# A change to a kernel

A Trainium2 kernel in raw Bass. Each change is traced through the code before it is run; then its result is given, and at the end why.

## The inputs

From the reference program:

~~~python
D_MODEL = 1024
BATCH = 1
SEQ = 256
DEPTH = 2
CTX_LEN = 256
GRID_W = 64
N_MOD = 9
D_FF = 2816
NORM_EPS = 1e-6
RWKV_HEAD = 64
D_RWKV = 3 * D_MODEL // 4
RWKV_HEADS = D_RWKV // RWKV_HEAD
DECAY_RANK = 64
ICLR_RANK = 64
GATE_RANK = 128
DECAY_SCALE = 0.606531
GN_EPS = 64e-5
D_FOURIER = D_MODEL // 4
FOURIER_GROUPS = 4
FOURIER_GROUP = D_FOURIER // FOURIER_GROUPS
D_A_IN = 3 * D_RWKV + DECAY_RANK + ICLR_RANK + GATE_RANK
D_EVEN_IN = D_A_IN + D_FOURIER
D_MIX_EVEN = D_RWKV + D_FOURIER
D_CONV = 3 * D_MODEL // 4
CONV_WIDTH = 31
POOL_WIDTHS = (2, 4, 8, 16)
D_POOL = D_MODEL // 4
POOL_GROUP = D_POOL // len(POOL_WIDTHS)
D_ODD_IN = 2 * D_CONV + D_POOL
D_MIX_ODD = D_CONV + D_POOL
HEAD_DIM = 64
ATTN_GROUPS = ((128, 1), (512, 4), (2048, 16))
N_GROUPS = len(ATTN_GROUPS)
HEADS_PER_GROUP = 6
N_ATTN_HEADS = N_GROUPS * HEADS_PER_GROUP
ATTN_WIDTH = N_ATTN_HEADS * HEAD_DIM
ATTN_OUT_WIDTH = HEADS_PER_GROUP * HEAD_DIM
NUM_BUCKETS = 32
MAX_DISTANCE = 2048
def setup_inputs(seed=0):
    out = dict(first_inputs(seed))
    for name, value in second_inputs(seed + 1).items():
        if name != "x":
            out[name + "_2"] = value
    return out
def setup_inputs(seed=0):
    import zlib
    import numpy as np
    out = dict(_drawn_inputs(seed))
    spreads = {}
    factors = {'ctx': 3.959,
     'c_ctx': 5.756,
     'e_k_k': 7.526,
     'e_gn_w': 7.342,
     'e_gn_b': 28.0,
     'o_conv_b': 8.0,
     'o_cnorm_g': 6.131,
     'o_pool_scale': 4.365,
     'rel_bias_2': 8.0,
     'b_in_2': 8.0}
    for name, (base, spread) in spreads.items():
        noise = np.random.default_rng([zlib.crc32(name.encode()), seed]).standard_normal(out[name].shape)
        drawn = base * np.exp(spread * noise) if base else spread * noise
        out[name] = __import__('jax').numpy.asarray(drawn.astype(out[name].dtype))
    for name, factor in factors.items():
        out[name] = (out[name] * factor).astype(out[name].dtype)
    return out
~~~

## The kernel

This version passes the check below. Parts that the changes do not touch are left out, as marked.

~~~python
from contextlib import ExitStack, contextmanager
import numpy as np
import concourse.bass as bass
from concourse import mybir
F32 = mybir.dt.float32
ALU = mybir.AluOpType
ACT = mybir.ActivationFunctionType
AX_X = mybir.AxisListType.X
P = 128
D = 1024
KD = D // P
SEQ = 256
DFF = 2816
KF = DFF // P
RW = 768
KR = RW // P
NMOD = 9
DS = 0.606531
GN_EPS = 64e-5
CONVW = 31
POOLW = (2, 4, 8, 16)
LAT = SEQ // P
BOTH_TILES = range(6, 19)
HEADS = 6
GROUPS = ((128, 1), (512, 4), (2048, 16))
RET_H = 4
ALPHA = 4 ** 0.25
NEG = -1.0e30
RING = 4
SLOT = 2048
DOWN_SLOT = 11 * P
STREAM = []
ADA_TILES = 72
ADA_PAIRS = 2 * ADA_TILES // 2
ADA_RING = 4
ADA_FIRST = 8
ADA_SHIFT = ADA_FIRST // 2
ADA_ORDER = tuple(range(KD, 2 * KD)) + tuple(range(KD)) + tuple(range(2 * KD, 2 * ADA_TILES))
ADA_DOWN = 6
def _ffn(name, gate_up, up, down, l):
    return [(name + "_gu", 22, 1, "quarters", gate_up, l, up), (name + "_down", 16, 2, "down", down, l, 0)]
def _seven(name, gate_up, up, down, l):
    return [(name + "_gu", 22, 1, "quarters", gate_up, l, up), (name + "_down", 12, 3, "quarters_down", down, l, 0)]
SEVEN = ("f2_0", "f1_1", "f2_1", "fx_0", "fx_1")
STREAM += _ffn("f1_0", "ffn1_w_gu", DFF, "ffn1_w_down", 0)
STREAM += [("e_in", 11, 1, "cols", "e_w_in", 0, 0), ("e_out", 4, 1, "cols", "e_w_out", 0, 0)]
STREAM += _seven("f2_0", "ffn2_w_gu", DFF, "ffn2_w_down", 0) + _seven("f1_1", "ffn1_w_gu", DFF, "ffn1_w_down", 1)
STREAM += [("o_in", 6, 1, "pair", "o_w_in", 0, RW), ("o_q", 1, 1, "cols", "o_w_in", 0, 2 * RW),
           ("o_out", 4, 1, "cols", "o_w_out", 0, 0)]
STREAM += _seven("f2_1", "ffn2_w_gu", DFF, "ffn2_w_down", 1)
for _l in range(2):
    STREAM += [(f"qk_a{_l}", 9, 1, "quarters_cols", "w_in_2", _l, 0), (f"v_a{_l}", 5, 1, "quarters_cols", "w_in_2", _l, 2304),
               (f"qk_r{_l}", 8, 1, "quarters_cols", "w_in_2", _l, 3456), (f"v_r{_l}", 8, 1, "cols", "w_in_2", _l, 5504),
               (f"g_r{_l}", 8, 1, "quarters_cols", "w_in_2", _l, 7552), (f"gate{_l}", 8, 1, "quarters_cols", "w_in_2", _l, 9600),
               (f"ap{_l}", 4, 1, "flat", "w_attn_proj_2", _l, 0), (f"rp{_l}", 8, 1, "tall", "w_ret_proj_2", _l, 0),
               (f"out{_l}", 4, 1, "cols", "w_out_2", _l, 0)]
    STREAM += _seven(f"fx_{_l}", "w_ffn_gate_2", "w_ffn_up_2", "w_ffn_down_2", _l)
WEIGHTS = ("ffn1_w_gu", "ffn1_w_down", "ffn2_w_gu", "ffn2_w_down", "e_w_in", "e_w_out", "o_w_in", "o_w_out",
           "w_in_2", "w_attn_proj_2", "w_ret_proj_2", "w_out_2", "w_ffn_gate_2", "w_ffn_up_2", "w_ffn_down_2")
SLOT_USED = {"cols": SLOT, "pair": SLOT, "down": DOWN_SLOT, "tall": SLOT, "flat": 3 * 256, "quarters": SLOT, "quarters_cols": SLOT,
             "quarters_down": SLOT}
class Stage:
    pass
def place_stages():
    table, slot, group = {}, 0, 0
    for name, slots, per_group, cut, matrix, layer, col in STREAM:
        st = Stage()
        st.slots, st.per_group, st.cut, st.matrix, st.layer, st.col = slots, per_group, cut, matrix, layer, col
        st.first, st.group = slot, group
        table[name] = st
        slot, group = slot + slots, group + slots // per_group
    return table
ST = place_stages()
VEC = {}
_at = 0
for _name, _n in [("ada_b", 2 * 144), ("norm_g", 2 * 48), ("final_g", KD), ("mu", 20), ("w0", 12),
                  ("a0", 12), ("k_k", 6), ("k_a", 6), ("r_k", 6), ("gn_w", 6), ("gn_b", 6), ("conv_w", 6 * CONVW),
                  ("conv_b", 6), ("cnorm_g", 6), ("pool_scale", 2), ("b_in", 2 * 66), ("ln", 2 * 4 * KD),
                  ("eps6", 1), ("eps5", 1), ("gneps", 1), ("cond", 2 * KD)]:
    VEC[_name] = (_at, _n)
    _at += _n
NVEC = _at
class Steps:
    def __init__(self, known):
        self.known, self.found, self.count, self.open = known, {}, {}, {}
        self.sems = {}
    def step(self, name):
        engine = name.split(".")[0]
        assert name not in self.found, name
        self.count[engine] = self.count.get(engine, 0) + 1
        self.found[name] = [self.count[engine], 0]
        if engine in self.open:
            self.open[engine].append(name)
        return self.sems[engine], 1
    def past(self, name, i=0):
        if self.known is None:
            return self.sems[name.split(".")[0]], 1
        at, per = self.known[name]
        return self.sems[name.split(".")[0]], (at + per * i if per else at)
    @contextmanager
    def loop(self, eng, engine, turns):
        start = self.count.get(engine, 0)
        self.open[engine] = []
        with eng.Fori(0, turns) as i:
            yield i
        per = self.count.get(engine, 0) - start
        for name in self.open.pop(engine):
            self.found[name][1] = per
        self.count[engine] = start + per * turns
class Slot:
    def __init__(self, st, i, j):
        self.i = i
        self.l = RING * i + j
        self.n = st.first + j + RING * i
        self.pos = (st.first + j) % RING
        self.turn = (st.first + j) // RING + i
        g = j // st.per_group
        self.group = st.group + g + (RING // st.per_group) * i
        self.par = (st.group + g) % 2
        self.opens = j % st.per_group == 0
        self.closes = j % st.per_group == st.per_group - 1
        self.half = j % st.per_group
        self.item = g + (RING // st.per_group) * i
def program(nc, A, known):
    S = Steps(known)
    step, past = S.step, S.past
    with ExitStack() as ctx:
        def sb(name, *shape):
            return ctx.enter_context(nc.sbuf_tensor(name, [P, *shape], F32))
        def sem(name):
            return ctx.enter_context(nc.semaphore(name))
        ring = sb("ring", RING, SLOT)
        h = sb("h", 2, KD, SEQ)
        y = sb("y", 2, KD, SEQ)
# ... lines 135 to 147 left out
        ps = ctx.enter_context(nc.psum_tensor("ps", [P, 8, 512], F32))
# ... lines 149 to 159 left out
        def V(name, k=0, n=1):
            at = VEC[name][0]
            if isinstance(k, int):
                return vec[:, at + k:at + k + n]
            return vec[:, bass.ds(k + at, n)]
        for e in ("pe", "dve", "act", "pool"):
            S.sems[e] = sem(f"{e}_step")
        cond_in = sem("cond_in")
        ada_landed = [sem(f"ada{k}_landed") for k in range(ADA_RING)]
        shift_landed = [sem(f"shift{k}_landed") for k in range(ADA_SHIFT)]
        wide_summed = sem("wide_weights_summed")
        landed = [sem(f"slot{k}_landed") for k in range(RING)]
# ... lines 172 to 215 left out
        def hidden_tile(l):
            return l // 2 + 11 * (l % 2)
        def pairs_of(s, name):
            return (4, 0) if name.endswith("_gu") else (min(4, 11 - 4 * s.half), 4 * s.half)
        def quarter(s, i, n=4):
            return ring[:, s.pos, 512 * i:512 * i + n * P]
        def summed_at(s, name):
            return 34 * SEVEN.index(name.rsplit("_", 1)[0]) + (22 if name.endswith("_down") else 0) + s.l + 1
        BEFORE = {"n1": "f1_0_down", "n2": "e_out", "n3": "f2_0_down", "n4": "f1_1_down", "n5": "o_out", "n6": "f2_1_down"}
        def updated(name, g):
            return ST[name].group + g + 3
        def squares_of(name):
            return (y[:, 0:2], 1) if name == "n1" else (squares.unsqueeze(1), 2)
        PROJECTIONS = {"qk_a": (0, 0), "v_a": (9, None), "qk_r": (14, 18), "g_r": (22, 34), "gate": (30, 50)}
        def stage_of(name):
            return name[:-1], int(name[-1])
        def projected_at(s, name):
            base, l = stage_of(name)
            return 38 * l + PROJECTIONS[base][0] + s.l + 1
        def bias_at(s, name):
            base, l = stage_of(name)
            return 66 * l + PROJECTIONS[base][1] + 2 * s.l
        def projection_sums(s, name):
            return (late_sums if name[0] == "g" else early_sums)[:, s.n % 2]
        def projection_quads(s, name):
            return (late_quads if name[0] == "g" else early_quads)[:, s.n % 2]
        def quarters_bank(s):
            return ps[:, 2 * s.par:2 * s.par + 2, :].rearrange("p a b -> p (a b)").rearrange("p (a t) -> p a t", t=P)
        def seven_slots(name):
            return [(s, name + part) for part in ("_gu", "_down") for s in slots_flat(name + part)]
        def released(name):
            return ST[name].group + 2
# ... lines 248 to 304 left out
        CONV_PE = 2
        CONV_DVE = KR - CONV_PE
# ... lines 307 to 315 left out
        quads = take(2, 8, P)
        ada_shifts = arena[:, 0:ADA_SHIFT * 2 * D].rearrange("p (n c d) -> p n c d", n=ADA_SHIFT, c=2)
        cursor[0] = KF * 512
        wide_in_sums = take(4, 4, SEQ)
        wide_sums = take(2, 4, 512)
        wide_quads = take(2, 8, SEQ)
        ada_ring = take(ADA_RING, 2, D)
        cond = take(2, D)
        ada_products = take(2, D)
        cursor[0] = 0
        qk_a = take(18, SEQ)
        v_a = take(2, 1280)
        qk_r = take(16, SEQ)
        v_r = take(2, 2048)
        g_r = take(16, SEQ)
        gates = take(16, SEQ)
        brow = take(1280 + 2048)
        strip = take(18, SEQ)
        scratch_at = cursor[0]
        sc_sb = take(2, 3 * SEQ)
        pt_sb = take(6, P)
        a_m, a_nm, a_l, a_rl = take(2), take(2), take(2), take(2)
        rot_a, rot_b = take(2, SEQ), take(2, SEQ)
        cursor[0] = scratch_at
        st_sb = take(2, SEQ)
        o_sb = take(4, SEQ)
        o_sq = take(4, SEQ)
        o_rs = take(SEQ)
        cursor[0] = 15360
        early_sums, early_quads, row_steps = take(2, 4, 512), take(2, 4, P), take(5, P)
        cursor[0] = 0
        late_sums, late_quads = take(2, 4, 512), take(2, 4, P)
        h_sums = y[:, 0].rearrange("p k t -> p (k t)").rearrange("p (i j t) -> p i j t", i=4, j=4)
        y_a = h[:, 1, 0:6, :].rearrange("p a b -> p (a b)")[:, 0:3 * SEQ].rearrange("p (a b) -> p a b", a=3)
        rope = h[:, 1, 6:8, :]
        decay = y[:, 1].rearrange("p (h m) t -> p h m t", m=2)
        def tile_of(s, m, n=SEQ):
            return ps[:, s.par, m * SEQ:(m + 1) * SEQ] if n == SEQ else ps[:, 2 * s.par + m, 0:n]
        def tiles_of(s):
            return ps[:, s.par, :].rearrange("p (m t) -> p m t", m=2)
        def seg2(bank, n=1):
            return ps[:, bank, :].rearrange("p (s t) -> p s t", s=2)
        shift_rows = sg[:].rearrange("p a b -> p (a b)")
        dist_bias = pt_sb.rearrange("p a b -> p (a b)")[:, 0:512]
        strips = bass.AP(A["scratch"].tensor, 255, [[511, P], [P * 512, 18], [1, SEQ]])
        UNITS = 2 * KR
        LEVELS = 6
        ORDER = ((2, 3, 0, 1), (3, 2, 1, 0))
        FIRST, SECOND = slice(0, 64), slice(64, P)
        def unit(u):
            return 0 <= u < UNITS
        def sides(u):
            return (FIRST, SECOND) if u % 2 == 0 else (SECOND, FIRST)
        def readout_of(p):
            t = KR - 1 if p == UNITS + 1 else (p - 4) // 2 if p % 2 == 0 else -1
            return t if 0 <= t < KR else None
        QT = [(hd, qt) for hd in range(HEADS) for qt in range(2)]
        HALVES = 32
        def attention_at(i):
            due = lambda n: n // 2 if n % 2 == 0 and 0 <= n < 2 * len(QT) else None
            return due(i), due(i - 3), due(i - 5)
        def retention_at(i):
            return [(i - at) // 6 if (i - at) % 6 == 0 and 0 <= (i - at) // 6 < RET_H else None for at in (1, 3, 4, 5, 6, 7)]
        CONV_BANKS = (2, 3)
        CONV_ORDER = (0, 1, 4, 5, 2, 3)
        def landed_by(name, s):
            return 16 * (s.turn + 1)
        def ada_turn(pair):
            return (pair if pair < ADA_SHIFT else pair - ADA_SHIFT) // ADA_RING
        def wide_bank(s):
            return ps[:, 4 * s.par:4 * s.par + 4, :].rearrange("p a b -> p (a b)").rearrange("p (a t) -> p a t", t=SEQ)
        def ada_sum_of(n):
            return n + min(n + 1, 5 * KD)
        block = ctx.enter_context(nc.Block())
        @block.sync
        def _(sp):
            sp.dma_start(h[:], A["x"]).then_inc(x_in, 16)
            for name, *_rest in STREAM:
                used = SLOT_USED[ST[name].cut]
                for s in slots(sp, "sp", name, peel=(name == "f1_0_gu")):
                    if name == "f1_0_gu" and isinstance(s.n, int) and 0 < s.n < RING:
                        sp.wait_ge(shift_landed[ADA_SHIFT - 1], 16)
                    if not (isinstance(s.n, int) and s.n < RING):
                        sp.wait_ge(slots_used, s.n - (RING - 1))
                    sp.dma_start(ring[:, s.pos, 0:used],
                                 A[f"w_{name}"][bass.ds(s.l, 1)].rearrange("a p c -> p (a c)")).then_inc(landed[s.pos], 16)
            for k in range(0, KD, 2):
                sp.wait_ge(*past(f"act.final{k + 1}"))
                sp.dma_start(A["out"][:, k:k + 2], h[:, 0, k:k + 2]).then_inc(out_done, 16)
            sp.wait_ge(out_done, 16 * KD // 2)
        @block.gpsimd
        def _(pool):
            pool.dma_start(cond.rearrange("p a b -> p (a b)"), A["cond"].to_broadcast([P, 2 * D])).then_inc(cond_in, 16)
            pool.dma_start(vec[:], A["vec"]).then_inc(vec_in, 16)
            for n in range(ADA_RING):
                pool.dma_start(ada_ring[:, n], A["ada_t"][n]).then_inc(ada_landed[n], 16)
            for n in range(ADA_SHIFT):
                pool.dma_start(ada_shifts[:, n], A["ada_t"][ADA_SHIFT + n]).then_inc(shift_landed[n], 16)
            for n in range(2 * ADA_SHIFT, ADA_PAIRS):
                last_of = n - ADA_RING if n - ADA_RING >= 2 * ADA_SHIFT else n - ADA_RING - ADA_SHIFT
                pool.wait_ge(*past(f"dve.ada_sum{ada_sum_of(2 * last_of + 1)}"))
                pool.dma_start(ada_ring[:, n % ADA_RING], A["ada_t"][n]).then_inc(ada_landed[n % ADA_RING], 16)
            pool.wait_ge(psum_free, released("e_in"))
            pool.dma_start(masks, A["masks"]).then_inc(even_in, 16)
            pool.dma_start(dft, A["dft"]).then_inc(even_in, 16)
            nc.gpsimd.memset(shift_pad, 0.0).then_inc(*step("pool.pad_zero"))
            pool.dma_start(ups, A["ups"][0]).then_inc(ups_in, 16)
            pool.wait_ge(psum_free, released("e_out"))
            nc.gpsimd.memset(t_inv, 0.0).then_inc(*step("pool.t_zero"))
            pool.wait_ge(even_in, 32)
            def level_of(u, lev):
                mask = level_mask[:, u % 2, lev].unsqueeze(1).to_broadcast([P, 8, 64])
                nc.gpsimd.tensor_tensor(am[:, lev % 2].rearrange("p h c t -> p (h c) t"),
                                        n_own[:, u % 2].rearrange("p h c t -> p (h c) t"), mask,
                                        ALU.mult).then_inc(*step(f"pool.am{u}_{lev}"))
            for p in range(-1, UNITS):
                if unit(p):
                    for lev in range(2, LEVELS):
                        pool.wait_ge(*past(f"pe.x{p}_{lev - 2}"))
                        if lev == 2:
                            pool.wait_ge(*past(f"dve.tt{p}_0"))
                        level_of(p, lev)
                if unit(p + 1):
                    if (p + 1) % 2 == 0 and p > 0:
                        pool.wait_ge(*past(f"pe.up{(p + 1) // 2}"))
                        pool.dma_start(ups, A["ups"][(p + 1) // 2 + 1]).then_inc(ups_in, 16)
                    elif p == -1:
                        pool.wait_ge(*past("pe.up0"))
                        pool.dma_start(ups, A["ups"][1]).then_inc(ups_in, 16)
                    if unit(p):
                        pool.wait_ge(*past(f"pe.x{p}_{LEVELS - 2}"))
                    pool.wait_ge(*past(f"act.n_own{p + 1}"))
                    level_of(p + 1, 0)
                    if unit(p):
                        pool.wait_ge(*past(f"pe.x{p}_{LEVELS - 1}"))
                    level_of(p + 1, 1)
            pool.wait_ge(ups_in, 16 * (KR + 1))
            taps_made = [0]
            def two_taps():
                i = 2 * taps_made[0]
                if i < CONV_PE * CONVW:
                    at = VEC["conv_w"][0] + CONV_DVE * CONVW + i
                    nc.gpsimd.tensor_tensor(taps[:, i:i + 2], ident[:].unsqueeze(1).to_broadcast([P, 2, P]),
                                            vec[:, at:at + 2].unsqueeze(2).to_broadcast([P, 2, P]), ALU.mult) \
                        .then_inc(*step(f"pool.tap{taps_made[0]}"))
                    taps_made[0] += 1
            def weight_sums(name, normed, part=("_gu", "_down")):
                for s, stage in seven_slots(name):
                    if not stage.endswith(part):
                        continue
                    if stage.endswith("_gu") and s.l == 2:
                        pool.wait_ge(*past(f"dve.{normed}_y{KD - 1}"))
                    if name in ("f2_0", "f1_1") and s.l > 3:
                        two_taps()
                    n = pairs_of(s, stage)[0]
                    both, less, rest = (w_sums[:, s.pos, i, 0:n * P] for i in (0, 1, 3))
                    pool.wait_ge(landed[s.pos], landed_by(stage, s))
                    nc.gpsimd.tensor_tensor(both, quarter(s, 2, n), quarter(s, 3, n), ALU.add) \
                        .then_inc(*step(f"pool.both_{s.key}"))
                    pool.wait_ge(*past(f"pool.both_{s.key}"))
                    nc.gpsimd.tensor_tensor(less, both, quarter(s, 0, n), ALU.subtract) \
                        .then_inc(*step(f"pool.less_{s.key}"))
                    pool.wait_ge(*past(f"pool.less_{s.key}"))
                    nc.gpsimd.tensor_tensor(rest, quarter(s, 1, n), less, ALU.subtract).then_inc(pool_summed, 1)
            pool.wait_ge(*past(f"dve.mixed{KR - 1}"))
            weight_sums("f2_0", "n2")
            weight_sums("f1_1", "n3")
            pool.wait_ge(psum_free, released("o_in"))
            pool.dma_start(pool_params, A["pool_params"]).then_inc(pool_in, 16)
            weight_sums("f2_1", "n5", ("_gu",))
            pool.wait_ge(psum_free, released("f2_1_gu"))
            pool.dma_start(rope, A["rope"]).then_inc(two_in, 16)
            pool.dma_start(decay, A["decay"]).then_inc(two_in, 16)
            pool.dma_start(sc_sb[0:32, 0, 0:512], A["onehot"]).then_inc(two_in, 16)
            pool.dma_start(sc_sb[0:32, 0, 512:530], A["rel_bias"]).then_inc(two_in, 16)
            pool.dma_start(sc_sb[0:18, 1, 0:512], A["distmask"]).then_inc(two_in, 16)
            weight_sums("f2_1", "n5", ("_down",))
            for l in range(2):
                if l:
                    pool.wait_ge(psum_free, released("g_r0"))
                pool.dma_start(brow, A["brow"][l:l + 1, :].to_broadcast([P, 3328])).then_inc(brow_in, 16)
                pool.wait_ge(psum_free, released(f"out{l}"))
                weight_sums(f"fx_{l}", f"ln{l}0")
        @block.tensor
        def _(pe):
            mm = nc.tensor.matmul
            def linear(name, x, n, kts=KD, tiles=2, ready=None, behind=None, half_ready=None):
                st = ST[name]
                for s in (slots_flat(name) if ready or behind else slots(pe, "pe", name)):
                    pe.wait_ge(landed[s.pos], landed_by(name, s))
                    if half_ready and s.l < 2:
                        pe.wait_ge(*past(half_ready(s.l)))
                    if s.opens:
                        pe.wait_ge(psum_free, s.group + 1)
                    for m in range(tiles):
                        for k in range(kts):
                            if ready and s.l == 0 and m == 0:
                                pe.wait_ge(*past(ready(k)))
                            w = ring[:, s.pos, (k * tiles + m) * P:(k * tiles + m + 1) * P]
                            if n == SEQ:
                                out, rhs_ = tile_of(s, m), x(k + kts * s.half)
                            else:
                                out, rhs_ = seg2(2 * s.par + m), x(k + kts * s.half)
# ... lines 519 to 531 left out
            def sum_tiles(name, parts, out, ready):
                for k, part in enumerate(parts):
                    if ready(k):
                        pe.wait_ge(*past(ready(k)))
                    last = mm(out, ones[:], part, start=(k == 0), stop=(k == len(parts) - 1))
                last.then_inc(*step(f"pe.{name}"))
            def idle_products(n):
                for _ in range(n):
                    mm(ps[:, 7, 0:P], ones[:], blk[:], start=True, stop=True)
# ... lines 541 to 550 left out
                def behind(g):
                    if g:
                        group(g - 1)
                    if g == groups - 1:
                        group(g)
# ... lines 556 to 563 left out
                def behind(g):
                    if g:
                        group(g - 1)
                    if g == 3:
                        group(g)
# ... lines 569 to 576 left out
            REGION = {1: 0, 2: 1, 6: 2, 7: 3, 4: 4, 5: 5, 3: 6}
# ... lines 578 to 692 left out
            def at(hd, c):
                return slice((4 * hd + c) * 64, (4 * hd + c) * 64 + 64)
# ... lines 695 to 738 left out
            def part(lo, hi=None):
                return ps[:, 2, lo:lo + P if hi is None else hi]
# ... lines 741 to 796 left out
            def chunk_step(u, n):
                if unit(u):
                    (chunk_rhs, chunk_u, chunk_y)[n % 3](u, n // 3)
# ... lines 800 to 807 left out
            def key_norm(t):
                pe.wait_ge(*past(f"act.kk_sq{t}"))
                pe.wait_ge(*past(f"act.sig{t}"))
                mm(ps[:, 3, :], blk[:], kk, start=True, stop=True).then_inc(*step(f"pe.kk_sum{t}"))
            def values_tok(t):
                pe.wait_ge(*past(f"act.sig{t}"))
                for c in range(4):
                    last = nc.tensor.transpose(ps[:, 4, c * P:(c + 1) * P], z_a[:, 12 + t, c * P:(c + 1) * P], ident[:])
                last.then_inc(*step(f"pe.v_tok{t}"))
# ... lines 817 to 887 left out
            def readout_mean(t):
                pe.wait_ge(*past(f"act.y_ch{t}"))
                mm(ps[:, 7, 0:SEQ], blk[:], y_ch, start=True, stop=True).then_inc(*step(f"pe.gn_sum{t}"))
            def readout_var(t):
                pe.wait_ge(*past(f"act.gn_sq{t}"))
                mm(ps[:, 5, 0:SEQ], blk[:], gn_sq, start=True, stop=True).then_inc(*step(f"pe.gn_var{t}"))
            def bonus_sum(t):
                pe.wait_ge(*past(f"dve.bonus{t}"))
                pe.wait_ge(*past(f"dve.t{2 * t}_0"))
                mm(ps[:, 4, 0:SEQ], blk[:], bonus, start=True, stop=True).then_inc(*step(f"pe.coef{t}"))
# ... lines 898 to 982 left out
            for l in range(2):
# ... lines 984 to 1018 left out
                HALF = ((1, 2, 5, 7), (6, 3, 4))
# ... lines 1020 to 1092 left out
                def ret_var(hd):
                    pe.wait_ge(*past(f"act.osq{l}_{hd}"))
                    for vt in range(4):
                        last = mm(ps[:, 7, SEQ:2 * SEQ], ones[:], o_sq[:, vt], start=(vt == 0), stop=(vt == 3))
                    last.then_inc(*step(f"pe.ovar{l}_{hd}"))
# ... lines 1098 to 1139 left out
            def square(name, g, segs=1):
                sq, tiles = squares_of(name)
                act.wait_ge(psum_free, updated(BEFORE[name], g))
                f(sq[:, :, tiles * g:tiles * g + tiles], h[:, 0:segs, tiles * g:tiles * g + tiles, :], ACT.Square) \
                    .then_inc(*step(f"act.{name}_sq{g}"))
            def norm(name, segs, l, idx, final=False):
                act.wait_ge(*past(f"pe.{name}_sum"))
                f(rs[:, 0:segs], seg2(4)[:, 0:segs], ACT.Sqrt, bias=V("eps6"), scale=1.0 / D) \
                    .then_inc(*step(f"act.{name}_std"))
                for k in range(KD):
                    if name == "n0" and k == 0:
                        act.wait_ge(*past("pe.shifts"))
                        f(shift_rows[0:2], ps[0:2, 6:8, :].rearrange("p a b -> p (a b)"), ACT.Copy).then_inc(*step("act.shifts"))
                        act.wait_ge(*past("dve.n0_shift"))
                    act.wait_ge(*past(f"dve.{name}_y{k}"))
                    if final:
                        last = f(h[:, 0, k], y[:, 0, k], ACT.Copy)
                    else:
                        for sgm in range(segs):
                            last = f(y[:, sgm, k], y[:, sgm, k], ACT.Identity,
                                     bias=mod[:, l, 3 * idx, k, sgm:sgm + 1])
                    last.then_inc(*step(f"act.{name}_y{k}"))
# ... lines 1162 to 1208 left out
            def key_square(t):
                act.wait_ge(*past(f"dve.kkr{t}"))
                f(kk, kkr, ACT.Square).then_inc(*step(f"act.kk_sq{t}"))
            def x_copy(u, lev):
                act.wait_ge(*past(f"pe.x{u}_{lev}"))
                rows = slice(0, P) if lev < LEVELS else sides(u)[1]
                f(flat(x_sb)[rows], ps[rows, 0, :], ACT.Copy).then_inc(*step(f"act.x{u}_{lev}"))
            def rhs_copy(u, j):
                if unit(u):
                    act.wait_ge(*past(f"pe.rhs{u}_{j}"))
                    f(rhs, ps[:, 2, 0:P], ACT.Copy).then_inc(*step(f"act.rhs{u}_{j}"))
# ... lines 1220 to 1231 left out
            def gate_values(t):
                act.wait_ge(*past(f"pe.up{t}"))
                f(g_sb[t % 3], ps[:, 7, 0:SEQ], ACT.Copy).then_inc(*step(f"act.g{t}"))
                act.wait_ge(*past(f"pe.v_tok{t}"))
                f(v_tok[:, t % 2].rearrange("p c t -> p (c t)"), ps[:, 4, :], ACT.Copy).then_inc(*step(f"act.v_tok{t}"))
            def key_std(t):
                act.wait_ge(*past(f"dve.kk_max{t}"))
                f(kk, kk, ACT.Sqrt).then_inc(*step(f"act.kk_std{t}"))
# ... lines 1240 to 1250 left out
            def tok_copies(u):
                for what, bank, dst in (("b_tok", 3, b_tok), ("k_tok", 4, k_tok)):
                    act.wait_ge(*past(f"pe.{what}{u}"))
                    last = f(dst[:, u % 3].rearrange("p c t -> p (c t)"), ps[:, bank, :], ACT.Copy)
                last.then_inc(*step(f"act.k_tok{u}"))
            def strict_copies(u):
                lo, hi = sides(u)
                act.wait_ge(*past(f"pe.strict{u}"))
                f(n_own[:, u % 2].rearrange("p h c t -> p h (c t)"), ps[:, 5:8:2, 0:256], ACT.Copy)                     .then_inc(*step(f"act.n_own{u}"))
                f(n_off[lo, u % 2].rearrange("p h c t -> p h (c t)"), ps[lo, 5:8:2, 256:512], ACT.Copy)                     .then_inc(*step(f"act.n_off{u}"))
# ... lines 1261 to 1329 left out
            def squared(k):
                act.wait_ge(*past(f"dve.conv{k}_{CONVW - 1}"))
                f(u_sq[:, k], u_acc[:, k], ACT.Square).then_inc(*step(f"act.cn_sq{k}"))
# ... lines 1333 to 1364 left out
                def weights_copy(n):
                    act.wait_ge(*past(f"pe.pt{l}_{n}"))
                    nb = 3 * (QT[n][1] + 1)
                    f(pt_sb.rearrange("p a b -> p (a b)")[:, 0:nb * P],
                      ps[:, 5:7, :].rearrange("p a b -> p (a b)")[:, SEQ:SEQ + nb * P], ACT.Copy).then_inc(*step(f"act.pt{l}_{n}"))
# ... lines 1370 to 1375 left out
                def first_product(s, name):
                    act.wait_ge(slots_used, s.n + 1)
                    f(projection_quads(s, name)[:, 3], quarters_bank(s)[:, 0], ACT.Identity, bias=V("b_in", bias_at(s, name))) \
                        .then_inc(*step(f"act.{s.key}_one"))
# ... lines 1380 to 1434 left out
        def _(v):
            tt, ts, stt = nc.vector.tensor_tensor, nc.vector.tensor_scalar, nc.vector.scalar_tensor_tensor
            links = [0]
            def link(ins):
                links[0] += 1
                name = f"dve.link{links[0]}"
                ins.then_inc(*step(name))
                return name
            def norm(name, segs, gains, behind_first=None, meanwhile=None):
                if meanwhile:
                    whole_sum(*meanwhile)
                v.wait_ge(*past(f"act.{name}_std"))
                nc.vector.reciprocal(rs[:, 0:segs], rs[:, 0:segs]).then_inc(*step(f"dve.{name}_rstd"))
                v.wait_ge(*past(f"dve.{name}_rstd"))
                for k in range(KD):
                    for sgm in range(segs):
                        last = stt(y[:, sgm, k], h[:, sgm, k], gains(k, sgm), rs[:, sgm], ALU.mult, ALU.mult)
                    last.then_inc(*step(f"dve.{name}_y{k}"))
                    if k == 2 and behind_first:
                        behind_first()
# ... lines 1455 to 1466 left out
            def projection_slots(l):
                return [(s, f"{n}{l}") for n in PROJECTIONS for s in slots_flat(f"{n}{l}")]
            def whole_sum(s, name):
                for part in range(3):
                    projection_sum(s, name, part)
            def own_sum(s, stage):
                n = pairs_of(s, stage)[0]
                v.wait_ge(landed[s.pos], landed_by(stage, s))
                tt(w_sums[:, s.pos, 2, 0:n * P], quarter(s, 0, n), quarter(s, 2, n), ALU.subtract).then_inc(dve_summed, 1)
            def first_own_sums(name):
                for s, stage in seven_slots(name)[0:2]:
                    own_sum(s, stage)
# ... lines 1479 to 1510 left out
                def hidden(s):
                    v.wait_ge(*past(f"act.{s.key}"))
                    v.wait_ge(psum_free, s.group + 3)
                    tt(hid1[:, hidden_tile(s.l), 0], sg[:, s.par, 0:SEQ], quads[:, s.par, 0:2].rearrange("p a t -> p (a t)"),
                       ALU.mult).then_inc(*step(f"dve.{s.key}_hid"))
# ... lines 1516 to 1573 left out
                def finish(item, tiles):
                    for m in (0, 1):
                        k = 2 * item + m
                        last = stt(h[:, 0, k], tiles[:, m], gate[:, l, which, k, 0:1], h[:, 0, k], ALU.mult, ALU.add)
                    last.then_inc(psum_free, 1)
                return finish
            def scaled_sum(item, tiles):
                hv = h[:, 0, 2 * item:2 * item + 2, :]
                stt(hv, hv, ALPHA, tiles, ALU.mult, ALU.add).then_inc(psum_free, 1)
# ... lines 1583 to 1590 left out
            SHIFT_SUMS = range(2 * ADA_FIRST, 2 * (ADA_FIRST + KD))
            def adaln(count):
                for n in range(ada_at[0], min(ada_at[0] + count, 2 * ADA_TILES)):
                    l, col = divmod(ADA_ORDER[n], ADA_TILES)
                    if n % 2 == 0:
                        v.wait_ge(ada_landed[n // 2 % ADA_RING], 16 * (ada_turn(n // 2) + 1))
                    for sgm in range(2 if l == 0 and col < 5 * KD else 1):
                        m = ada_sums[0]
                        if m >= 2 and m - 2 not in SHIFT_SUMS:
                            v.wait_ge(*past(f"dve.ada_sum{m - 2}"))
                        nc.vector.tensor_tensor_reduce(
                            ada_products[:, m % 2], ada_ring[:, n // 2 % ADA_RING, n % 2], cond[:, sgm], 1.0,
                            V("ada_b", 144 * l + 2 * col + sgm), ALU.mult, ALU.add,
                            mod[:, l, col // KD, col % KD, sgm:sgm + 1]).then_inc(*step(f"dve.ada_sum{m}"))
                        ada_sums[0] = m + 1
                    assert m == ada_sum_of(n)
                    ada_at[0] = n + 1
            def gain_of(l, c):
                v.wait_ge(*past(f"dve.ada_sum{ada_sum_of(ADA_TILES * l + KD * (3 * c + 2) - 1 if l + c else KD - 1)}"))
                stt(gain[:, l, c].rearrange("p k s -> p (k s)"), mod[:, l, 3 * c + 1].rearrange("p k s -> p (k s)"), 1.0,
                    V("norm_g", 48 * l + 16 * c, 16), ALU.add, ALU.mult).then_inc(*step(f"dve.gain{l}_{c}"))
            def gate_of(l, c):
                v.wait_ge(*past(f"dve.ada_sum{ada_sum_of(ADA_TILES * l + KD * (3 * c + 3) - 1)}"))
                ts(gate[:, l, c].rearrange("p k s -> p (k s)"), mod[:, l, 3 * c + 2].rearrange("p k s -> p (k s)"),
                   1.0 if c == 1 else 0.5, None, ALU.mult).then_inc(*step(f"dve.gate{l}_{c}"))
            adaln(ADA_FIRST)
            gain_of(0, 0)
            v.wait_ge(*past("dve.gain0_0"))
            def first_shifts():
                v.wait_ge(*past("pe.shifts_t"))
                tt(mod[:, 0, 0].rearrange("p k s -> p (k s)"), ps[:, 5, 0:2 * KD], V("ada_b", 0, 2 * KD), ALU.add) \
                    .then_inc(*step("dve.n0_shift"))
            gains = lambda l, idx: (lambda k, sgm: gain[:, l, idx, k, sgm:sgm + 1])
            v.wait_ge(x_in, 16)
            norm("n0", 2, gains(0, 0), behind_first=first_shifts)
            ada_at[0], ada_sums[0] = ADA_FIRST + KD, SHIFT_SUMS.stop
            wide = list(slots_flat("f1_0_gu"))
            def wide_weight_sums(s, part):
                both, less, own, rest = (wide_sums[:, s.par, i] for i in range(4))
                if part == 0:
                    v.wait_ge(landed[s.pos], landed_by("f1_0_gu", s))
                    tt(both, quarter(s, 2), quarter(s, 3), ALU.add).then_inc(*step(f"dve.both_{s.key}"))
                    tt(own, quarter(s, 0), quarter(s, 2), ALU.subtract)
                    v.wait_ge(*past(f"dve.both_{s.key}"))
                    tt(less, both, quarter(s, 0), ALU.subtract).then_inc(*step(f"dve.less_{s.key}"))
                else:
                    v.wait_ge(*past(f"dve.less_{s.key}"))
                    tt(rest, quarter(s, 1), less, ALU.subtract).then_inc(wide_summed, 1)
            def wide_input_sums():
                near, far = y[:, :, 0:4], y[:, :, 4:8]
                v.wait_ge(*past(f"act.n0_y{KD - 1}"))
                tt(wide_in_sums[:, 0], near[:, 1], near[:, 0], ALU.subtract).then_inc(*step("dve.wide_in5"))
                tt(wide_in_sums[:, 2], far[:, 1], near[:, 1], ALU.subtract)
                v.wait_ge(*past("dve.wide_in5"))
                tt(wide_in_sums[:, 1], far[:, 1], wide_in_sums[:, 0], ALU.subtract).then_inc(*step("dve.wide_in6"))
                v.wait_ge(*past("dve.wide_in6"))
                tt(wide_in_sums[:, 3], far[:, 0], wide_in_sums[:, 1], ALU.subtract).then_inc(*step("dve.wide_in4"))
            def wide_tiles(s):
                bank, quad = wide_bank(s), wide_quads[:, s.par]
                ahead = wide[s.l + 2] if s.l + 2 < len(wide) else None
                v.wait_ge(*past(f"act.{s.key}_one"))
                tt(quad[:, 2:5:2], quad[:, 7:8].to_broadcast([P, 2, SEQ]), bank[:, 1:3], ALU.add) \
                    .then_inc(*step(f"dve.{s.key}_one"))
                if ahead:
                    wide_weight_sums(ahead, 0)
                v.wait_ge(*past(f"dve.{s.key}_one"))
                tt(quad[:, 6], quad[:, 4], bank[:, 5], ALU.add).then_inc(*step(f"dve.{s.key}_three"))
                tt(quad[:, 5], quad[:, 4], bank[:, 3], ALU.add).then_inc(*step(f"dve.{s.key}_two"))
                v.wait_ge(*past(f"dve.{s.key}_three"))
                tt(quad[:, 3], quad[:, 6], bank[:, 6], ALU.add).then_inc(*step(f"dve.{s.key}_gate"))
                v.wait_ge(*past(f"dve.{s.key}_two"))
                tt(quad[:, 0:2], quad[:, 5:6].to_broadcast([P, 2, SEQ]), bank[:, 4:6], ALU.add).then_inc(psum_free, 1)
                if ahead:
                    wide_weight_sums(ahead, 1)
            wide_input_sums()
            for s in wide[1:3]:
                wide_weight_sums(s, 0)
                wide_weight_sums(s, 1)
            for s in wide:
                tile = hid[:, hidden_tile(s.l)].rearrange("p s t -> p (s t)")
                if s.l == 0:
                    v.wait_ge(*past(f"act.{s.key}"))
                    tt(tile, sg[:, s.par], ps[:, 4 * s.par + 1, :], ALU.mult).then_inc(psum_free, 1)
                    adaln(2)
                    continue
                wide_tiles(s)
                if s.l < 20:
                    adaln(1 if s.l < 11 else 2)
                v.wait_ge(*past(f"act.{s.key}"))
                v.wait_ge(psum_free, s.group + 3)
                last = tt(tile, sg[:, s.par], wide_quads[:, s.par, 0:2].rearrange("p a t -> p (a t)"), ALU.mult)
                if s.l >= 20:
                    last.then_inc(*step(f"dve.f1_0_hidden{s.l - 20}"))
                else:
                    adaln(1 if s.l < 11 else 2)
            gate_of(0, 0)
            v.wait_ge(*past("dve.gate0_0"))
            for s in slots_flat("f1_0_down"):
                if s.closes:
                    v.wait_ge(slots_used, s.n + 1)
                    for sgm in range(2):
                        hv = h[:, sgm, s.item, :]
                        last = stt(hv, ps[:, 2 * s.par, sgm * SEQ:(sgm + 1) * SEQ], gate[:, 0, 0, s.item, sgm:sgm + 1], hv,
                                   ALU.mult, ALU.add)
                    last.then_inc(psum_free, 1)
                adaln(ADA_DOWN)
                if s.l == 13:
                    for l in range(2):
                        for c in range(3):
                            if (l, c) != (0, 0):
                                gain_of(l, c)
                                gate_of(l, c)
            v.wait_ge(*past("dve.gate1_2"))
            norm("n1", 2, gains(0, 1))
            ts(omu, V("mu", 0, 20), -1.0, 1.0, ALU.mult, ALU.add)
            ts(omka, V("k_a", 0, 6), -1.0, 1.0, ALU.mult, ALU.add)
            ts(hmu, V("mu", 0, 20), 0.5, None, ALU.mult).then_inc(*step("dve.mus"))
            v.wait_ge(*past("dve.mus"))
            v.wait_ge(*past("pool.pad_zero"))
            for s in slots_flat("e_in"):
                v.wait_ge(slots_used, s.n + 1)
                tiles = (2 * s.l, 2 * s.l + 1)
                if tiles[0] >= 20:
                    nc.vector.tensor_copy(z_f, ps[:, 2 * s.par:2 * s.par + 2, 0:SEQ]).then_inc(psum_free, 1)
                    continue
                pad, t_ = shift_pad[:, s.par], shift_t[:, s.par]
                if all(n in BOTH_TILES for n in tiles):
                    segs, cuts = 2, [(slice(0, 2), 2)]
                elif not any(n in BOTH_TILES for n in tiles):
                    segs, cuts = 1, [(slice(0, 2), 1)]
                else:
                    segs, cuts = 2, [(slice(0, 1), 2), (slice(1, 2), 1)]
                for ms, n in cuts:
                    last = nc.vector.tensor_copy(
                        pad[:, ms, 0:n, 1:SEQ + 1],
                        ps[:, 2 * s.par:2 * s.par + 2, :].rearrange("p m (s t) -> p m s t", s=2)[:, ms, 0:n])
                last.then_inc(psum_free, 1)
                v.wait_ge(psum_free, s.group + 3)
                for ms, n in cuts:
                    last = tt(t_[:, ms, 0:n], pad[:, ms, 0:n, 0:SEQ], pad[:, ms, 0:n, 2:SEQ + 2], ALU.add)
                last.then_inc(*step(f"dve.{s.key}_t"))
                v.wait_ge(*past(f"dve.{s.key}_t"))
                for m in range(2):
                    n = 2 if tiles[m] in BOTH_TILES else 1
                    ts(t_[:, m, 0:n], t_[:, m, 0:n], hmu[:, tiles[m]:tiles[m] + 1], None, ALU.mult) \
                        .then_inc(*step(f"dve.{s.key}_h{m}"))
                for m in range(2):
                    n = 2 if tiles[m] in BOTH_TILES else 1
                    v.wait_ge(*past(f"dve.{s.key}_h{m}"))
                    last = stt(z_a[:, tiles[m], 0:n * SEQ].rearrange("p (s t) -> p s t", s=n),
                               pad[:, m, 0:n, 1:SEQ + 1], omu[:, tiles[m]:tiles[m] + 1], t_[:, m, 0:n], ALU.mult, ALU.add)
                last.then_inc(*step(f"dve.{s.key}_z"))
            v.wait_ge(*past("dve.e_in_u9_z"))
            v.wait_ge(psum_free, released("e_out"))
            nc.vector.memset(mid[:], 0.0).then_inc(*step("dve.z_done"))
            v.wait_ge(*past("act.four_out"))
            v.wait_ge(*past("act.mix_acts"))
            four_eight = lambda bank: ps[:, bank, :].rearrange("p (n t) -> p n t", n=8)
            eight = lambda ap: ap.rearrange("p h c t -> p (h c) t")
            eye_eight = eye64.unsqueeze(1).to_broadcast([P, 8, 64])
            def r_of(t):
                return z_a[:, t, 0:SEQ]
            def scaled_key(t):
                ts(kkr, z_a[:, 6 + t, :], V("k_k", t), None, ALU.mult).then_inc(*step(f"dve.kkr{t}"))
            def level_done(u, lev):
                q = u % 2
                v.wait_ge(*past(f"pe.t{u}_{lev}"))
                tt(eight(tri[:, q]), eight(tri[:, q]), four_eight(0), ALU.subtract).then_inc(*step(f"dve.t{u}_{lev}"))
                v.wait_ge(*past(f"pe.tt{u}_{lev}"))
                tt(eight(tri_t[:, q]), eight(tri_t[:, q]), four_eight(1), ALU.subtract).then_inc(*step(f"dve.tt{u}_{lev}"))
            def first_blocks_t(u):
                v.wait_ge(*past(f"pool.am{u}_0"))
                tt(eight(tri_t[:, u % 2]), eye_eight, eight(am[:, 0]), ALU.subtract).then_inc(*step(f"dve.tt{u}_0"))
            def first_blocks(u):
                v.wait_ge(*past(f"pe.x{u}_0"))
                tt(eight(tri[:, u % 2]), eye_eight, four_eight(7), ALU.subtract).then_inc(*step(f"dve.t{u}_0"))
            def joined(u):
                lo, hi = sides(u)
                v.wait_ge(*past(f"pe.tt{u}_{LEVELS}"))
                ts(t_inv[lo, u % 2, :, :, hi].rearrange("p h c t -> p (h c) t"),
                   ps[lo, 1, :].rearrange("p (n t) -> p n t", n=8), -1.0, None, ALU.mult).then_inc(*step(f"dve.t_off{u}"))
            def minus_u(u, j):
                if unit(u):
                    v.wait_ge(*past(f"pe.u{u}_{j}"))
                    ts(nu_sb, ps[:, 2, P:2 * P], -1.0, None, ALU.mult).then_inc(*step(f"dve.u{u}_{j}"))
            def chunk_out(u, j):
                if unit(u):
                    v.wait_ge(*past(f"pe.y{u}_{j}"))
                    if j < 3:
                        stt(state, ps[:, 2, 256:384], carry[:, u % 3, j:j + 1], blk[:], ALU.mult, ALU.mult) \
                            .then_inc(*step(f"dve.state{u}_{j}"))
                    if j >= LAT:
                        nc.vector.tensor_copy(y_tok[:, u // 2 % 2, u % 2, ORDER[u % 2][j]], ps[:, 2, 384:512]) \
                            .then_inc(*step(f"dve.y{u}_{j}"))
            def sums(u):
                d = u % 2
                v.wait_ge(*past(f"act.sig{u // 2}" if d else f"act.sig_first{u // 2}"))
                if unit(u - 1):
                    v.wait_ge(*past(f"dve.carry{u - 1}"))
                nc.vector.tensor_tensor_scan(cum_f, scan_reset.rearrange("p a b -> p (a b)"), sig[:, d], 0.0,
                                             ALU.mult, ALU.add).then_inc(*step(f"dve.cum{u}"))
                v.wait_ge(*past(f"dve.cum{u}"))
                nc.vector.tensor_copy(mid[:, 0], cum[:, :, 63]).then_inc(*step(f"dve.mid{u}"))
                v.wait_ge(*past(f"dve.mid{u}"))
                tt(cum, cum, mid[:, 0].unsqueeze(2).to_broadcast([P, 4, P]), ALU.subtract).then_inc(*step(f"dve.cen{u}"))
                v.wait_ge(*past(f"dve.cen{u}"))
                tt(cum2_f, cum_f, sig[:, d], ALU.subtract).then_inc(*step(f"dve.cum2_{u}"))
            def key_scales(u):
                d, t = u % 2, u // 2
                if unit(u - 1):
                    v.wait_ge(*past(f"pe.k_mix{u - 1}"))
                ts(kd, rate[:, d], V("k_a", t), omka[:, t:t + 1], ALU.mult, ALU.add).then_inc(*step(f"dve.kd_a{u}"))
                tt(bb, kk, rate[:, d], ALU.mult).then_inc(*step(f"dve.bb{u}"))
            def key_of(u):
                d, t = u % 2, u // 2
                v.wait_ge(*past(f"dve.kd_a{u}"))
                tt(kd, kd, z_a[:, 6 + t, :], ALU.mult).then_inc(*step(f"dve.kd{u}"))
                v.wait_ge(*past(f"dve.kd{u}"))
                if d == 0:
                    nc.vector.tensor_copy(kdsum, kd[:, 0:SEQ]).then_inc(*step(f"dve.kdsum{u}"))
                else:
                    tt(kdsum, kdsum, kd[:, 0:SEQ], ALU.add).then_inc(*step(f"dve.kdsum{u}"))
                    v.wait_ge(*past(f"dve.kdsum{u}"))
                    stt(bonus, r_of(t), V("r_k", t), kdsum, ALU.mult, ALU.mult).then_inc(*step(f"dve.bonus{t}"))
            def scaled(u):
                d, g = u % 2, u % 3
                end = P - 1 if d == 0 else 0
                own, ex = (cum, cum2) if d == 0 else (cum2, cum)
                v.wait_ge(*past(f"act.exp{u}"))
                tt(kr[:, g, 0:4], kk.rearrange("p (c t) -> p c t", c=4), ex, ALU.mult)
                tt(kr[:, g, 4:6], r_of(u // 2).rearrange("p (c t) -> p c t", c=2), own[:, 0:2], ALU.mult)
                tt(bt, bb, p_inv_f, ALU.mult)
                tt(kt_, kd, p_inv_f, ALU.mult).then_inc(*step(f"dve.kt{u}"))
                for j in range(3):
                    last = tt(carry[:, g, j:j + 1], own[:, ORDER[d][j], end:end + 1],
                              mid[:, 1, ORDER[d][j + 1]:ORDER[d][j + 1] + 1], ALU.mult)
                last.then_inc(*step(f"dve.carry{u}"))
            def masked_lat(u):
                d, g = u % 2, u % 3
                v.wait_ge(*past(f"pe.k_lat{u}"))
                for hd in range(2):
                    last = tt(k_lat[:, g, hd].rearrange("p c a t -> p c (a t)"),
                              ps[:, (6, 3)[hd], :].rearrange("p (c x) -> p c x", c=2),
                              pair_mask[:, d].rearrange("p a t -> p (a t)").unsqueeze(1).to_broadcast([P, 2, 2 * P]),
                              ALU.mult)
                last.then_inc(*step(f"dve.k_lat{u}"))
            def masked_mix(u):
                d, g = u % 2, u % 3
# ... lines 1839 to 1993 left out
            DESTINATION = {"qk_a": qk_a, "qk_r": qk_r, "g_r": g_r, "gate": gates}
# ... lines 1995 to 2181 left out
_OUT = (D, SEQ)
def _trace(nc, shapes, known):
    A = {k: nc.dram_tensor(f"in_{k}", s, F32, kind="ExternalInput").ap() for k, s in shapes.items()}
    A["out"] = nc.dram_tensor("out_0", (P, KD, SEQ), F32, kind="ExternalOutput").ap()
    A["scratch"] = nc.dram_tensor("dist_scratch", (18, P, 512), F32, kind="Internal").ap()
    return {name: tuple(at) for name, at in program(nc, A, known).found.items()}
def _constants():
# ... lines 2189 to 2202 left out
    out["masks"] = np.concatenate([own.transpose(2, 0, 1, 3).reshape(P, -1), pair.transpose(2, 0, 1, 3).reshape(P, -1),
                                   reset.reshape(P, -1), np.tile(np.eye(64), (2, 1))], 1).astype(f)
# ... lines 2205 to 2233 left out
def _layout(x):
# ... lines 2235 to 2245 left out
    cols = np.asarray(x["ada_w"], f).transpose(0, 2, 1).reshape(2 * ADA_TILES, P, D)[list(ADA_ORDER)]
    arrays["ada_t"] = cols.reshape(ADA_PAIRS, 2, P, D).transpose(0, 2, 1, 3)
    rows = np.asarray(x["ada_w"], f)[0, :, 0:D].reshape(ADA_SHIFT, 2, P, D)
    arrays["ada_t"] = np.concatenate([arrays["ada_t"][:ADA_SHIFT], rows.transpose(0, 2, 1, 3), arrays["ada_t"][2 * ADA_SHIFT:]])
    arrays["cond"] = np.concatenate([np.asarray(x["c"][0], f), np.asarray(x["c_ctx"], f)])[None]
    for name, n_slots, per_group, cut, matrix, layer, col in STREAM:
# ... lines 2252 to 2280 left out
    def put(name, a):
        at, n = VEC[name]
        vec[:, at:at + n] = a
# ... lines 2284 to 2333 left out
~~~

## The check

Each version is built for the chip and then run in the instruction-level simulator with its race detector on. The run must end, and the outputs must be finite and agree with the reference within bounds. A version can fail by a data race, a semaphore race, a deadlock, NaN or inf, wrong values, a read of memory that it has not written, or a refusal by the build. The simulator fills memory that was never written with NaN and refuses most reads of bytes that still belong to an earlier tile.

## Change 1, to the kernel above

~~~diff
--- before.py
+++ after.py
@@ -36,7 +36,7 @@
 ADA_FIRST = 8
 ADA_SHIFT = ADA_FIRST // 2
 ADA_ORDER = tuple(range(KD, 2 * KD)) + tuple(range(KD)) + tuple(range(2 * KD, 2 * ADA_TILES))
-ADA_DOWN = 6
+ADA_DOWN, ADA_IN = 3, 4
 def _ffn(name, gate_up, up, down, l):
     return [(name + "_gu", 22, 1, "quarters", gate_up, l, up), (name + "_down", 16, 2, "down", down, l, 0)]
 def _seven(name, gate_up, up, down, l):
@@ -1693,14 +1693,13 @@
                         last = stt(hv, ps[:, 2 * s.par, sgm * SEQ:(sgm + 1) * SEQ], gate[:, 0, 0, s.item, sgm:sgm + 1], hv,
                                    ALU.mult, ALU.add)
                     last.then_inc(psum_free, 1)
-                adaln(ADA_DOWN)
+                if s.l < 14:
+                    adaln(ADA_DOWN)
                 if s.l == 13:
-                    for l in range(2):
-                        for c in range(3):
-                            if (l, c) != (0, 0):
-                                gain_of(l, c)
-                                gate_of(l, c)
-            v.wait_ge(*past("dve.gate1_2"))
+                    for c in (1, 2):
+                        gain_of(0, c)
+                        gate_of(0, c)
+            v.wait_ge(*past("dve.gate0_2"))
             norm("n1", 2, gains(0, 1))
             ts(omu, V("mu", 0, 20), -1.0, 1.0, ALU.mult, ALU.add)
             ts(omka, V("k_a", 0, 6), -1.0, 1.0, ALU.mult, ALU.add)
@@ -1740,6 +1739,10 @@
                     last = stt(z_a[:, tiles[m], 0:n * SEQ].rearrange("p (s t) -> p s t", s=n),
                                pad[:, m, 0:n, 1:SEQ + 1], omu[:, tiles[m]:tiles[m] + 1], t_[:, m, 0:n], ALU.mult, ALU.add)
                 last.then_inc(*step(f"dve.{s.key}_z"))
+                adaln(ADA_IN)
+            for c in range(3):
+                gain_of(1, c)
+                gate_of(1, c)
             v.wait_ge(*past("dve.e_in_u9_z"))
             v.wait_ge(psum_free, released("e_out"))
             nc.vector.memset(mid[:], 0.0).then_inc(*step("dve.z_done"))
~~~

### Trace

1. The diff, hunk by hunk.
 - Constants: `ADA_DOWN` goes from 6 to 3, and `ADA_IN = 4` is new. They set how many adaLN tiles the Vector queue sums per slot.
 - f1_0_down loop: `adaln(ADA_DOWN)` runs only for `s.l < 14`. At `s.l == 13` only gains and gates (0,1) and (0,2) are made. The wait before norm n1 becomes `dve.gate0_2`. Touched: `ada_ring`, `ada_products`, `cond`, `mod`, `gain`, `gate`, `ada_landed`, `dve_step`.
 - e_in loop: `adaln(ADA_IN)` follows each z tile pair.
 - After the loop, gains and gates of layer 1 are made, before the `dve.e_in_u9_z` wait.

2. Tile count before f1_0_down. `adaln(ADA_FIRST)` takes tiles 0 to 7, and `ada_at[0] = ADA_FIRST + KD` moves the position to 16. In f1_0_gu, slot 0 adds 2 (18). Slots 1 to 10 call `adaln(1)` twice each, +20 (38). Slots 11 to 19 call `adaln(2)` twice each, +36 (74). Slots 20 and 21 add none.

3. f1_0_down. Previously 6 a slot reached 144 at slot 11 (74 + 66 = 140 after slot 10, and the last 4 in slot 11). Now slots 0 to 13 add 3 each: 77 after slot 0, 98 after slot 7, 116 after slot 13. Slots 14 and 15 add nothing. Tiles summed before e_in are therefore 0 to 115, whose pairs are 0 to 57.

4. e_in. The stream entry has 11 slots. Slot 10 has `tiles[0] >= 20` and does `continue`, so ten calls are possible. Taken alone they give 120 after slot 0, 132 after slot 3 and 144 after slot 6; later calls have an empty range. The amount is enough, if the loop is entered.

5. Does `assert m == ada_sum_of(n)` still hold? For n ≥ 39 the formula gives n + 40. Tiles from 40 on run one segment each, since the two-segment condition needs `col < 5 * KD` in layer 0. Tile 116 gets sum number 156 = 116 + 40. The numbering depends only on the order, so the assert stays true and no tile is skipped.

6. Do the gains and gates follow their sums? `gain_of(0, 2)` waits for tile 8·8 − 1 = 63, and `gate_of(0, 2)` for tile 71. Both are below 116 at slot 13. `gate_of(1, 2)` waits for tile 72 + 71 = 143, which precedes it in the queue if e_in finishes. The n1 norm uses `gains(0, 1)`; gain0_1 is stepped ahead of gate0_2, so the wait on `dve.gate0_2` covers it by its higher count. No fault here.

7. Who feeds tiles 116 onward? The gpsimd queue does: `for n in range(2 * ADA_SHIFT, ADA_PAIRS)`, so n = 8 to 71, each with a `pool.wait_ge` on `dve.ada_sum{ada_sum_of(2 * last_of + 1)}` before its DMA. First trip n = 8: last_of = 4, which is < 8, so it becomes 8 − 4 − 4 = 0, tile 1. Middle trip n = 40: last_of 36, tile 73. Trip n = 61: last_of 57, tile 115, sum 155, available after down slot 13. Trip n = 62: last_of 58, tile 117, sum 157. Last trip n = 71: last_of 67, tile 135, sum 175.

8. Can the ring supply the e_in calls? Pairs 58 to 61 may be loaded by trips 58 to 61, since trip 61 needs only tile 115. Tiles 116 to 123 would be present. The ring itself would keep turning if the Vector queue kept summing.

9. What does the Vector queue need to enter e_in? Between n1 and the loop stands:
`v.wait_ge(*past("pool.pad_zero"))`.
That step is attached to `nc.gpsimd.memset(shift_pad, 0.0).then_inc(*step("pool.pad_zero"))`, in the same gpsimd body after the whole adaLN load loop and after `pool.wait_ge(psum_free, released("e_in"))`. Is anything able to raise `pool_step` earlier? The printed gpsimd body is complete from its start to this memset. Its earlier increments go to `cond_in`, `vec_in`, `ada_landed` and `shift_landed`, none to `pool_step`. The memset is the first pool step, value 1.

10. Following both queues. gpsimd issues trips up to n = 61, then blocks at n = 62 waiting for the sum of tile 117. The Vector queue has summed only to tile 115, finishes n1 and the `mus` work, then blocks on `pool.pad_zero`. Tile 117 is summed by `adaln(ADA_IN)` in e_in slot 0, behind that wait. The memset sits behind trips 62 to 71. Each waits for the other. `dve_step` can grow only by Vector instructions, so nothing from another engine releases it.
 Formerly `adaln` had reached 144 before this wait, so gpsimd passed trip 71 freely.

11. Could the count wait be met by other Vector steps? `known` holds the exact Vector step number of ada_sum157 in this version, which is later than gate0_2, n1 and `dve.mus`. The Vector queue stops before reaching it, so it cannot be met.

12. Second suspicion: do `ada_ring`, `cond` and `ada_products` share bytes with the e_in buffers? They start at arena offset 11264 + 3·4096 = 23552 and run to 35840. The placement of `z_a`, `shift_pad`, `shift_t`, `masks`, `dft` and `ups` is in left-out lines, so it stays open. gpsimd never reaches its masks, dft and memset lines and the Vector queue never enters the loop, so those writes do not happen before the stall.

13. Operands: no new instruction form appears; only the places of existing ones move. No space changes, and nothing for the build to refuse shows.

14. Weighing. The cycle between gpsimd trip 62 (needs tile 117) and the Vector wait on `pool.pad_zero` holds on every schedule. A possible overlap of arena buffers lies behind it. The forecast is that the run stops at the entry to e_in.

Verdict before the run: it deadlocks (chance of passing: 2 in 100).

### Result

The version deadlocked.

~~~text
DeadlockException: Deadlock detected!
simulate(): machine quiescent with 40 timeline(s) still parked — deadlock:
  Core 0: DVE waits for PL, PL waits for DVE.
  The program has branches, so an instruction said to be still to come may never run.
  Core 0: DVE is stuck at I-21368 (EventSemaphore, just before kernel.py:1723): pool_step (Sem103) is 0 and must be >= 1. PL I-1503 (Memset, kernel.py:421) would add 1, 
~~~

## Trying a fix

Step 10 of the trace found this fault. The message's DVE wait for `pool_step` >= 1 is `pool.pad_zero`; PL I-1503 is the memset that would raise it, behind load trip 62. A repair must issue masks, dft and that memset between trips 61 and 62, keeping the later sums in e_in. The message is cut after the Memset entry.

~~~diff
--- before.py
+++ after.py
@@ -38,4 +38,5 @@
 ADA_ORDER = tuple(range(KD, 2 * KD)) + tuple(range(KD)) + tuple(range(2 * KD, 2 * ADA_TILES))
 ADA_DOWN, ADA_IN = 3, 4
+ADA_EARLY = 58 + ADA_RING
 def _ffn(name, gate_up, up, down, l):
     return [(name + "_gu", 22, 1, "quarters", gate_up, l, up), (name + "_down", 16, 2, "down", down, l, 0)]
@@ -412,8 +413,10 @@
             for n in range(ADA_SHIFT):
                 pool.dma_start(ada_shifts[:, n], A["ada_t"][ADA_SHIFT + n]).then_inc(shift_landed[n], 16)
-            for n in range(2 * ADA_SHIFT, ADA_PAIRS):
-                last_of = n - ADA_RING if n - ADA_RING >= 2 * ADA_SHIFT else n - ADA_RING - ADA_SHIFT
-                pool.wait_ge(*past(f"dve.ada_sum{ada_sum_of(2 * last_of + 1)}"))
-                pool.dma_start(ada_ring[:, n % ADA_RING], A["ada_t"][n]).then_inc(ada_landed[n % ADA_RING], 16)
+            def ada_loads(first, end):
+                for n in range(first, end):
+                    last_of = n - ADA_RING if n - ADA_RING >= 2 * ADA_SHIFT else n - ADA_RING - ADA_SHIFT
+                    pool.wait_ge(*past(f"dve.ada_sum{ada_sum_of(2 * last_of + 1)}"))
+                    pool.dma_start(ada_ring[:, n % ADA_RING], A["ada_t"][n]).then_inc(ada_landed[n % ADA_RING], 16)
+            ada_loads(2 * ADA_SHIFT, ADA_EARLY)
             pool.wait_ge(psum_free, released("e_in"))
             pool.dma_start(masks, A["masks"]).then_inc(even_in, 16)
@@ -421,4 +424,5 @@
             nc.gpsimd.memset(shift_pad, 0.0).then_inc(*step("pool.pad_zero"))
             pool.dma_start(ups, A["ups"][0]).then_inc(ups_in, 16)
+            ada_loads(ADA_EARLY, ADA_PAIRS)
             pool.wait_ge(psum_free, released("e_out"))
             nc.gpsimd.memset(t_inv, 0.0).then_inc(*step("pool.t_zero"))
~~~

Trip 61 needs only tile 115, so the memset is reached and e_in can start. Pairs 58 to 61 feed slots 0 and 1, and their sums release trips 62 onward. Trip 71 needs tile 135, summed in slot 4, before the e_out waits. The main risk is space: left-out placements may put e_in buffers over `ada_ring`, `cond` or `ada_products`, between 23552 and 35840, which would now show as a race. That makes the outcome about even. Chance of passing: 48 in 100.

The patched version passed the check.

The run confirms that the cycle is gone and that the simulator meets no race in e_in; the patched version was not run on a chip. The patch cures the fault and keeps the later sums. The last ten loads now stand behind masks, dft, the memset and the first `ups` load. Trip 62 needs the sum of tile 117, which comes behind the memset in any case. "must issue masks, dft and that memset between trips 61 and 62" is too strict: the memset is what the wait needs, and with its wait on `psum_free` it could stand anywhere from behind trip 57 to ahead of the wait of trip 62.

## Why change 1 failed

The rule that decides the case: the Vector and gpsimd queues issue in program order, and an instruction behind an unmet wait does not issue until the wait is met. Before the change the Vector queue had made every `adaln` sum ahead of its wait, so no load trip depended on work behind it.

A chip would hang too: the Trainium skill (debugging Trainium hangs) lists unsatisfiable semaphore waits as a cause. Not run on one.

The trace in hindsight. The forecast was right. Steps 7, 9 and 10 decided it.

Two details were wrong, and neither touches the verdict. Step 9 lists the gpsimd increments ahead of the memset without `even_in`, which the masks and dft DMAs raise; still none goes to `pool_step`. Step 3 counts tiles 0 to 115 as summed, and step 5 says that no tile is skipped, but `adaln` passes over tiles 8 to 15, whose values `first_shifts` takes from `ps`.

Step 12 rested on left-out placements and stayed open. The failing run does not settle it. The patched version keeps the moved `adaln` calls and met no race there, so the simulator found no such fault.

To carry over. When a producer's work is moved later in one queue, past a wait on a second queue, check whether the second queue's signal for that wait stands behind a wait that needs the moved work. Where that wait is in a loop, count the first trip that needs it.
